# A change to a kernel

A Trainium2 kernel in raw Bass. Each change is traced through the code before it is run; then its result is given, and at the end why.

## The inputs

From the reference program:

~~~python
D_MODEL = 1024
BATCH = 1
SEQ = 512
DEPTH = 2
MIX_WIDTH = D_MODEL // 2
RET_HEADS = 4
RET_V_DIM = MIX_WIDTH // RET_HEADS
RET_QK_DIM = RET_V_DIM // 2
RET_CHUNK = 128
SC_WIDTH = MIX_WIDTH
SC_KERNEL = 3
CF_WIDTH = MIX_WIDTH
CF_KERNEL = 31
N_BRANCH = 3
D_FF = int(round(8 * D_MODEL / 3 / 256)) * 256
FFN_KERNEL = 3
ROPE_BASE = 10000.0
EPS = 1e-6
IN_SIZES = [RET_HEADS * RET_QK_DIM, RET_HEADS * RET_QK_DIM, MIX_WIDTH, MIX_WIDTH,
            SC_WIDTH, SC_WIDTH, SC_WIDTH, CF_WIDTH, CF_WIDTH, N_BRANCH * D_MODEL]
IN_WIDTH = sum(IN_SIZES)
CHUNK = 64
GM_WIDTH = 1024
GM_GROUPS = 4
GM_BLOCK = 128
MLA_HEADS = 8
MLA_NOPE = 128
MLA_ROPE = 64
MLA_VDIM = 128
MLA_QK_DIM = MLA_NOPE + MLA_ROPE
MLA_Q_RANK = 384
MLA_KV_RANK = 256
MLA_WIDTH = MLA_HEADS * MLA_VDIM
ROPE_THETA = 10000.0
Q_BLOCK = 128
LRU_WIDTH = 1280
LRU_BLOCKS = 16
LRU_BW = LRU_WIDTH // LRU_BLOCKS
LRU_C = 8.0
CONV_W = 4
N_IN = sum(IN_SIZES_2)
_drawn_inputs = setup_inputs
def setup_inputs(seed=0):
    out = dict(first_inputs(seed))
    for name, value in second_inputs(seed + 1).items():
        if name != "x":
            out[name + "_2"] = value
    return out
def setup_inputs(seed=0):
    import zlib
    import numpy as np
    out = dict(_drawn_inputs(seed))
    spreads = {}
    factors = {'cf_ln_b': 6.903,
     'pre_norm_g_2': 3.065,
     'gm_ln_g_2': 8.0,
     'gm_ln_b_2': 8.0,
     'gm_bs_2': 7.64,
     'mla_q_norm_g_2': 8.0,
     'mla_kv_norm_g_2': 8.0,
     'lru_conv_b_2': 22.772,
     'lru_b_a_2': 64.0,
     'lru_b_x_2': 64.0,
     'post_norm_g_2': 4.797}
    for name, (base, spread) in spreads.items():
        noise = np.random.default_rng([zlib.crc32(name.encode()), seed]).standard_normal(out[name].shape)
        drawn = base * np.exp(spread * noise) if base else spread * noise
        out[name] = __import__('jax').numpy.asarray(drawn.astype(out[name].dtype))
    for name, factor in factors.items():
        out[name] = (out[name] * factor).astype(out[name].dtype)
    return out
~~~

## The kernel

This version passes the check below. Parts that the changes do not touch are left out, as marked.

~~~python
from contextlib import ExitStack
import concourse.bass as bass
import numpy as np
from concourse import mybir
F32 = mybir.dt.float32
F32R = mybir.dt.float32r
ALU = mybir.AluOpType
ACT = mybir.ActivationFunctionType
AX_X = mybir.AxisListType.X
P = 128
S = 512
NT = S // P
EPS = 1e-6
MLA_SCALE = (128 + 64) ** -0.5
CH = 1024
D1 = {"q": 0, "k": 256, "v": 512, "g": 1024, "sb": 1536, "sc": 2048, "sx": 2560, "ca": 3072, "cb": 3584,
      "gate": 4096}
D2 = {"u": 0, "v": 1024, "za": 2048, "cq": 3072, "ckv": 3456, "kr": 3712, "zb": 3776, "xc": 4800, "zc": 6080,
      "gate": 7360}
NF = 22
def fm(name, arr, layer, ks, cols, row=0):
    return (name, [(arr, layer, row + k * P, P, cols) for k in ks])
def rng(a, n=P):
    return (a, a + n)
FAR = (((1, 0, 32),), ((-1, 64, 64), (1, 0, 64)), ((-1, 112, 16), (1, 0, 16)), ((-1, 64, 64), (1, 0, 64)), ((-1, 96, 32),))
def stacked(j):
    return j % 5 % 2 == 0
# ... lines 28 to 33 stand in the diff
        for c, n in WO:
            out.append((f"{L}/wo{c}{n}", [(w, l, (2 * c + i) * P, P, rng(512 * n, 512)) for i in range(2)]))
    for l in range(2):
        A = "w_in"
        def one(nm, base, j):
            out.append(fm(f"{l}/{nm}{j}", A, l, range(8), rng(base + j * P)))
# ... lines 40 to 68 left out
    for l in range(2):
        A, L = "w_in_2", l + 2
# ... lines 71 to 93 left out
        def proj(nm, w, nk, b):
            def gate(j):
                one(f"gate{nm}_", D2["gate"] + 1024 * b, j)
            def product(j):
                if nk == 8:
                    out.append(fm(f"{L}/pr{nm}_{j}", w, l, range(8), rng(j * P)))
                else:
                    out.append(fm(f"{L}/pr{nm}_{j}", w, l, range(5), rng(j * P)))
                    out.append(fm(f"{L}/pr{nm}_{j}+", w, l, range(5, 10), rng(j * P)))
# ... lines 103 to 105 left out
            for n, j in enumerate(PAIR_J[nm]):
                gate(j)
                gate(j + 1)
                product(2 * n)
                product(2 * n + 1)
            if nm == "b":
# ... lines 112 to 121 stand in the diff
            one("za", D2["za"], j)
        proj("a", "w_proj_a_2", 8, 0)
        for h in range(2):
            for j in range(5 * h, 5 * h + 5):
                one("xc", D2["xc"], j)
            one("zc", D2["zc"], 5 * h)
            for j in range(5 * h, 5 * h + 5):
                out.append((f"{L}/lru{j}", [(w, l, kind, j, "lru") for w in ("lru_w_a_2", "lru_w_x_2")
                                            for kind in ("own", "far")]))
                if j % 5 < 4:
                    one("zc", D2["zc"], j + 1)
# ... lines 133 to 135 left out
def width(chunk):
    return sum(P if p[4] == "lru" else p[4][1] - p[4][0] for p in chunk[1])
def vec_map(items):
    at, out = 0, {}
# ... lines 140 to 143 left out
V1, NV1 = vec_map([("scw", 12), ("cfw", 124), ("cfb", 4),
                   ("lng", 4), ("lnb", 4), ("fcw", 132)])
V2, NV2 = vec_map([("qg", 3), ("kvg", 2), ("cw", 40), ("cb", 10), ("ba", 10), ("bx", 10),
# ... lines 147 to 165 stand in the diff
    if c not in PART:
        return (("lo", c),)
    return ("sums", CHUNKS[c][0][:-2], 3), ("lo", c + 2)
SUMS_AT = {"b": (64, 65, 66, 55), "a": (46, 47, 48, 54), "c": (31, 28, 29, 30)}
def sums_free(name, q):
    L, nm, j = int(name[0]), name[6], int(name[8])
# ... lines 172 to 174 left out
    return {"b": ("done", ("ob", L, 7)), "a": ("gated", L, "b", 7), "c": c}[nm]
SLOT, FURTHER = CH + 64, 16
# ... lines 177 to 196 left out
class Signal:
    value = {}
    def __init__(self, sem, step=1):
        self.sem, self.step, self.n = sem, step, 0
    def up(self, *events):
        self.n += self.step
        for e in events:
            Signal.value[e] = (self.sem, self.n)
        return self.sem, self.step
def at(*event):
    return Signal.value.get(event, (None, 0))
# ... lines 208 to 211 left out
    def wait_ge(self, sem, value):
        pass
# ... lines 214 to 216 left out
    def wait_ge(self, sem, value):
        assert sem is not None and value > 0, "a wait for what nothing signals"
        if self.past.get(id(sem), 0) < value:
            self.past[id(sem)] = value
            self.e.wait_ge(sem, value)
class Banks:
    def __init__(self):
        self.turn, self.held, self.tile, self.of = 0, set(), [None] * 8, {}
    def take(self, key, hold=False):
        while self.turn in self.held:
            self.turn = (self.turn + 1) % 8
        b = self.turn
        self.turn = (b + 1) % 8
        if hold:
            self.held.add(b)
        before, self.tile[b], self.of[key] = self.tile[b], key, b
        return b, before
    def let_go(self, key):
        self.held.discard(self.of[key])
    def take_from(self, key, old, hold=False):
# ... lines 237 to 239 left out
        before, self.tile[b], self.of[key] = self.tile[b], key, b
# ... lines 241 to 247 left out
        for _ in range(n):
# ... lines 249 to 267 left out
    for L in (0, 1):
# ... lines 269 to 274 left out
    for L in (2, 3):
# ... lines 276 to 289 left out
def steps(L, b, n):
    after = [f"{L}/gate{b}_{PAIR_J[b][n + 1]}*{q}" for q in range(3)] if n + 1 < len(PAIR_J[b]) else \
# ... lines 292 to 296 left out
SUM_AT = {"q": (61, 32, 35), "k": (67, 38, 40), "ln": (62, 24, 28)}
# ... lines 298 to 310 left out
def build(nc, x_in, wst, vec, cst, tab, gmb, gains_in, out):
    ctx = ExitStack()
    with ctx:
        def sb(name, shape, dt):
            return ctx.enter_context(nc.sbuf_tensor(name, shape, dt))
        def sem(name):
            return ctx.enter_context(nc.semaphore(name))
# ... lines 318 to 328 left out
        wl = sb("wl", [P, NSP * CH], F32R)
# ... lines 330 to 332 left out
        half, eps = sm[:, 144:152], sm[:, 152:153]
        views = {}
        zeros = nc.alloc_sbuf_tensor_at("zeros", [P, P], F32, offset=base + 4 * 50 * S)[:, :]
        def view(kind, dt, col, n):
            name = f"{kind}{col}_{n}"
            if name not in views:
                views[name] = nc.alloc_sbuf_tensor_at(name, [P, n], dt, offset=base + 4 * col)[:, :]
# ... lines 340 to 345 stand in the diff
            return [(R(hi + k), R(lo + k)) for k in range(n)]
        def xt(t, n):
            return X[:, (2 * t + n) * S:(2 * t + n + 1) * S]
# ... lines 349 to 365 left out
        def mixed(m, lo, dt=F32R):
            name = f"mixed{m}{lo}{'f' if dt == F32 else ''}"
            if name not in views:
                col = NB * S + PLACE[m] + lo * CH
                views[name] = nc.alloc_sbuf_tensor_at(name, [P, CH], dt, offset=base + 4 * col)[:, :]
            return views[name]
        def quarter(hf, a):
            t = slice(256 * hf, 256 * hf + 256)
            return [(R(4 * a + k)[:, t], R(8 + 4 * a + k)[:, t]) for k in range(4)]
        def h_quarter(lo, hf, a):
            h = view("h", F32R, 0, 16 * S)[:, (8 * lo + 4 * a) * S:(8 * lo + 4 * a + 4) * S].bitcast(F32)
            return h.rearrange("p (k s) -> p k s", k=4)[:, :, 256 * hf:256 * hf + 256]
        def combined(m):
# ... lines 379 to 384 stand in the diff
            return [raw[:, (r + q // 2) % NRAW, (S if q else 0):(2 * S if q else S)], t] if q < 3 else [t]
        def stat(t):
# ... lines 387 to 394 left out
        def split_at(c):
            if c in KEPT:
                return tuple(view("r", F32R, i * S, CH) for i in KEPT[c])
            n = RING[c] % NSP * SLOT + (FURTHER if c in PART or CHUNKS[c][0] in IN_HALVES else 0)
            m = RING[c] % NSP * CH
            return wh[:, n:n + CH], wl[:, m:m + CH]
# ... lines 401 to 406 left out
        def vec1(L, name, n=0):
            return vt[:, L % 2, V1[name] + n:]
        def vec2(L, name, n=0):
            return vt[:, L % 2, V2[name] + n:]
        s_raw = [sem(f"s_raw{i}") for i in range(NRAW)]
        s_out = sem("s_out")
        group_done = Signal(sem("s_group_done"))
        hi_cut, lo_cut = (Signal(sem(n)) for n in ("s_hi_cut", "s_lo_cut"))
        act_tile, act_hi, act_square = (Signal(sem(n)) for n in ("s_act_tile", "s_act_hi", "s_act_square"))
        dve_tile, dve_lo, dve_tap, dve_col = (Signal(sem(n)) for n in ("s_dve_tile", "s_dve_lo", "s_dve_tap",
                                                                       "s_dve_col"))
        pool_tile, pool_sum, pool_col = (Signal(sem(n)) for n in ("s_pool_tile", "s_pool_sum", "s_pool_col"))
        signals = [group_done, hi_cut, lo_cut, act_tile, act_hi, act_square, dve_tile, dve_lo, dve_tap,
                   dve_col, pool_tile, pool_sum, pool_col]
# ... lines 421 to 426 stand in the diff
            if name not in loads:
                loads[name] = sem(f"s_{name}")
            Signal.value[("landed", name)] = (loads[name], 16)
            return loads[name], 16
        def lru_tmp(j):
            return F(52 + j % 2), F(66 + j % 3), F(54 + j % 2), F(64 + j % 2)
        banks = Banks()
        def bank(key):
            return ps[:, banks.of[key], :]
        def tensor(e, w):
            def take(key, hold=False):
                b, before = banks.take(key, hold)
                if before is not None:
                    w.wait_ge(*at("free", before))
                return ps[:, b, :]
            def take_from(key, old, hold=False):
                b, before = banks.take_from(key, old, hold)
                w.wait_ge(*at("free", before))
# ... lines 445 to 447 left out
            def three(o, ah, al, bh, bl, start, stop):
                mm(o, ah, bh, start, False)
                mm(o, ah, bl, False, False)
                return mm(o, al, bh, False, stop)
            def weights(name):
                c = NAME[name]
                w.wait_ge(*at("hi", c))
                w.wait_ge(*at("lo", c))
                return split_at(c)
# ... lines 457 to 466 left out
            def slot(name):
                for step in BESIDE.get(NAME[name], ()):
                    small_step(*step)
# ... lines 470 to 526 left out
            def rows_by(B, t, n, ks, xs, h, l, cols, last_k, closes=None):
                ts = slice(t * P, (t + 1) * P)
# ... lines 529 to 531 left out
                ends = (("done", ("y", B, t, n)),) if ks[-1] == last_k else ()
# ... lines 533 to 549 left out
            def boundary(B, xs):
                def rows(ts):
# ... lines 552 to 582 left out
            def after(B, order):
# ... lines 584 to 589 left out
            def gate_proj(L, b, g, p, ys, ready):
# ... lines 591 to 594 left out
                for j in range(8):
# ... lines 596 to 606 left out
                    closes = (("closed", NAME[name]),) if j % 2 else ()
                    last.then_inc(*group_done.up(("done", key), *closes))
# ... lines 609 to 616 left out
            def two_tiles(L, name, between):
                c = NAME[f"{name}*0"]
                first, second, third = (take((name, i)) for i in "abc")
                product(first, name, 0, 0, quarter(0, 0), True).then_inc(*group_done.up(("done", (name, "p1"))))
                for m in "1643":
                    w.wait_ge(*at("mixed_lo", L, m))
                product(second, name, 0, 1, combined("1"), True).then_inc(*group_done.up(("done", (name, "n5")), ("closed", c)))
                product(third, name, 1, 0, quarter(0, 1), True, True).then_inc(*group_done.up(("done", (name, "p2"))))
                w.wait_ge(*at("copied", name, "p1"))
                product(first, name, 1, 1, combined("6")).then_inc(*group_done.up(("done", (name, "u2")), ("closed", c + 1)))
                w.wait_ge(*at("copied", name, "n5"))
                product(second, name, 2, 0, combined("4"), False, True).then_inc(*group_done.up(("done", (name, "p3"))))
                between(0)
                w.wait_ge(*at("copied", name, "u2"))
                product(first, name, 2, 1, combined("3")).then_inc(*group_done.up(("done", (name, "u3")), ("closed", c + 2)))
                between(1)
                w.wait_ge(*at("copied", name, "u3"))
# ... lines 634 to 639 stand in the diff
                    key, n = ("pr", L, b, j), 8 if len(ys) == 8 else 5
                    for k0 in range(ks[0] - ks[0] % n, ks[-1] + 1, n):
                        name = f"{L}/pr{b}_{j}" + ("+" if k0 else "")
                        h, l = weights(name)
                        o = take(key) if ks[0] == 0 and k0 == 0 else bank(key)
# ... lines 645 to 649 left out
                        ends = (("done", key),) if part[-1] == len(ys) - 1 else ()
                        ends += (("closed", NAME[name]),) if part[-1] == k0 + n - 1 else ()
                        if ends:
                            last.then_inc(*group_done.up(*ends))
                whole = range(len(ys))
                cut = len(ys) // 2
# ... lines 656 to 661 stand in the diff
                for n, j in enumerate(PAIR_J[b]):
                    two_tiles(L, f"{L}/gate{b}_{j}", lambda i: some(2 * n + (i > 1), (whole[:cut], whole[cut:], whole)[i]))
                if b == "b":
# ... lines 665 to 667 left out
            def mixer1(L):
# ... lines 669 to 676 left out
                for c in range(4):
                    slot(f"{L}/v{c}")
                    h, l = weights(f"{L}/v{c}")
                    for t in range(NT):
                        ts = slice(t * P, (t + 1) * P)
# ... lines 682 to 685 left out
                        if c == 3:
                            closes = (("closed", NAME[f"{L}/v3"]),) if t == NT - 1 else ()
                            last.then_inc(*group_done.up(("done", ("v", L, t)), *closes))
                        elif t == NT - 1:
                            last.then_inc(*group_done.up(("closed", NAME[f"{L}/v{c}"])))
# ... lines 691 to 729 left out
            def mixer2(L):
# ... lines 731 to 736 left out
                for p in range(2):
                    slot(f"{L}/qr{p}")
                    h, l = weights(f"{L}/qr{p}")
                    for j in range(2):
# ... lines 741 to 744 left out
                        closes = (("closed", NAME[f"{L}/qr{p}"]),) if j else ()
                        last.then_inc(*group_done.up(("done", ("qr", L, 2 * p + j)), *closes))
                for n in range(2):
                    h, l = weights(f"{L}/vb{n}")
                    for t in range(NT):
                        o = take(("vb", L, n, t))
                        ts = slice(t * P, (t + 1) * P)
# ... lines 752 to 755 left out
                        closes = (("closed", NAME[f"{L}/vb{n}"]),) if t == NT - 1 else ()
# ... lines 757 to 782 left out
                def turn(h):
                    for a, ms in enumerate(((0,), (1,), (2, 3))):
# ... lines 785 to 791 left out
                        last.then_inc(*group_done.up(("done", ("pt", L, h, a))))
                def values(h):
                    o = take(("ob", L, h))
                    for a in range(3):
                        w.wait_ge(*at("turned", L, h, a))
                    for t in range(NT):
                        w.wait_ge(*at("vb", L, h // 4, t))
                        last = mm(o[:, t * P:S], F(47 + 4 * (h // 4) + t)[:, (h % 4) * P:(h % 4 + 1) * P],
                                  prob(h % 2)[:, TRI[t]:TRI[t] + S - t * P], t == 0, t == NT - 1)
                    last.then_inc(*group_done.up(("done", ("ob", L, h))))
                def last_gate(some):
# ... lines 803 to 807 left out
                    if some[-1] == 7:
                        last.then_inc(*group_done.up(("done", name), ("closed", NAME[name])))
                heads(0)
                scores(0)
                for h in range(8):
# ... lines 813 to 816 left out
                    if h:
                        values(h - 1)
                    turn(h)
                    if h < 7:
                        scores(h + 1)
# ... lines 822 to 843 stand in the diff
                for j in range(8):
                    if j < 7:
                        for nm in ("u", "za"):
                            tile(f"{L}/{nm}{j + 1}", xs)
                    for m in (j, j + 1) if j % 2 == 0 else ():
                        o = take(("mix", L, m))
                        w.wait_ge(*at("masked", L))
                        for b in range(NT):
# ... lines 852 to 854 left out
                        last.then_inc(*group_done.up(("done", ("mix", L, m))))
                gate_proj2(L, "a", pair(16, 24, 8), ("a_lo", L))
                for hf in range(2):
# ... lines 858 to 860 left out
                    for j in range(5 * hf, 5 * hf + 5):
# ... lines 862 to 864 left out
                        for c, key in ((0, "ra"), (2 * P, "ri")):
# ... lines 866 to 873 left out
                            closes = (("closed", NAME[f"{L}/lru{j}"]),) if key == "ri" else ()
                            last.then_inc(*group_done.up(("done", (key, L, j)), *closes))
# ... lines 876 to 888 left out
            after(0, ("e0", "e1", "t2", "e2", "t3", "e3"))
# ... lines 890 to 894 left out
        def scalar(e, w):
            cut_at = [0]
            def cut(upto):
# ... lines 898 to 905 stand in the diff
                    elif RING[c] >= NSP:
                        w.wait_ge(*at("closed", RING_AT[RING[c] - NSP]))
                    h, _ = split_at(c)
                    if c not in PART:
                        e.copy(h[:, 0:WIDTH[c]], sources(c)[0]).then_inc(*hi_cut.up(("hi", c)))
                        continue
                    for i, f in enumerate(sources(c)):
                        if i or PART[c] == 3:
                            w.wait_ge(*at("sums", CHUNKS[c][0][:-2], PART[c]))
                        e.copy(h[:, i * S:(i + 1) * S], f).then_inc(*hi_cut.up(("hi", c, i)))
            def slot(name):
                cut(NAME[name] + LA)
                for step in BESIDE.get(NAME[name], ()):
                    small_step(*step)
            def small_step(what, L=None, i=None, j=None):
                if what == "tap" and i == 30:
                    w.wait_ge(*at("glu", L, j))
                    w.wait_ge(*at("landed", f"vec{L}"))
                    e.activation(F(20 + j), F(16 + j), ACT.Identity, bias=vec1(L, "cfb", j)[:, 0:1],
                                 scale=vec1(L, "cfw", 31 * j + 30)[:, 0:1]).then_inc(*act_tile.up(("tap", L, 30, j)))
                elif what == "ret_norm":
                    rs = small(2 + i % 2)
                    w.wait_ge(*at("r_shift", L, i))
                    for n in range(NT):
                        ts = slice(n * P, (n + 1) * P)
                        e.activation(F(40 + i)[:, ts], bank(("o", L, i))[:, ts], ACT.Identity, bias=rs[:, 4 + n:5 + n],
                                     scale=rs[:, n:n + 1]).then_inc(*act_tile.up(("r_norm", L, i, n), ("free", ("o", L, i))))
# ... lines 933 to 941 left out
                elif what in ("ln_split", "ln_split2"):
                    second = what[8:]
                    acc, hi, _ = SUM_AT["ln"]
# ... lines 945 to 951 left out
                elif what == "n_split":
                    acc, hi, _ = SUM_AT[i]
# ... lines 954 to 962 left out
                elif what == "n_squares":
                    tiles, acc, tmp, D = ((47, 48, 49), 61, (62, 63), 384) if i == "q" else ((50, 51), 67, (68,), 256)
# ... lines 965 to 1000 left out
            def copied(key, dst, event, *more):
                w.wait_ge(*at("done", key))
                for x in more:
                    w.wait_ge(*x)
                e.copy(dst, bank(key)).then_inc(*act_tile.up(event, ("free", key)))
# ... lines 1006 to 1052 left out
            def gate_sigmoid(L, b, j):
                key = f"{L}/gate{b}_{j}"
                w.wait_ge(*at("done", key))
                w.wait_ge(*at(*gate_free(L, b, j)))
                e.activation(gate_at(L, b, j), bank(key), ACT.Sigmoid).then_inc(
                    *act_tile.up(("gate", L, b, j), ("free", key)))
# ... lines 1059 to 1073 left out
                e.copy(dst, bank((name, i))[:, halves(0)]).then_inc(*act_tile.up(("copied", name, what)))
# ... lines 1075 to 1214 left out
            def mixer2(L):
# ... lines 1216 to 1293 left out
                def turn(h):
                    for a, c in ((1, 384), (2, 384)):
                        key = ("pt", L, h, a)
                        w.wait_ge(*at("done", key))
                        if h > 1:
                            w.wait_ge(*at("done", ("ob", L, h - 2)))
                        e.copy(prob(h % 2)[:, TRI[a]:TRI[a] + c], bank(key)[:, 0:c]).then_inc(
                            *act_tile.up(("turned", L, h, a), ("free", key)))
                heads(0)
                scores(0)
                for h in range(8):
# ... lines 1305 to 1310 left out
                    turn(h)
                    if h < 7:
                        scores(h + 1)
# ... lines 1314 to 1327 stand in the diff
                for j in range(8):
                    if j < 7:
                        for nm in ("u", "za"):
# ... lines 1331 to 1336 left out
                    e.activation(q2, bank(key), ACT.Sigmoid).then_inc(*act_tile.up(("za_gate", L, j)))
# ... lines 1338 to 1342 left out
                for hf in range(2):
                    for t in range(5):
# ... lines 1345 to 1352 left out
                        e.activation(F(16 + t), bank(key), ACT.Identity, bias=vec2(L, "cb", j)[:, 0:1],
                                     scale=vec2(L, "cw", 4 * j + 3)[:, 0:1]).then_inc(*act_tile.up(("xc_tap", L, j, 0)))
# ... lines 1355 to 1429 left out
        def vector(e, w):
# ... lines 1431 to 1449 left out
                        e.tensor_copy(l[0:64, :, 1, :], h[0:64, :, 1, :]).then_inc(*lo_cut.up(("lo", c)))
# ... lines 1451 to 1453 left out
            def slot(name):
                cut(NAME[name] + LA)
                for step in BESIDE.get(NAME[name], ()):
                    small_step(*step)
# ... lines 1458 to 1463 left out
            def small_step(what, L=None, i=None, j=None):
# ... lines 1465 to 1499 left out
                elif what in ("ln_split", "ln_split2"):
                    second = what[8:]
                    acc, hi, lo = SUM_AT["ln"]
                    lo_part(F(acc), R(hi), R(lo), at("ln_hi" + second, L), ("ln_lo" + second, L))
                elif what == "n_split":
                    acc, hi, lo = SUM_AT[i]
# ... lines 1506 to 1657 left out
            def gated(L, b, j):
# ... lines 1659 to 1663 left out
                events = (("gated", L, b, j), ("sum", L, b, j)) if begins else (("prod", L, b, j),)
                e.tensor_tensor(F(M + j) if begins else q, q, bank(key), ALU.mult).then_inc(
                    *dve_tile.up(("free", key), *events))
# ... lines 1667 to 1831 left out
            def mixer2(L):
# ... lines 1833 to 1836 left out
                def after():
# ... lines 1838 to 1937 left out
                def turn(h):
                    key = ("pt", L, h, 0)
                    w.wait_ge(*at("done", key))
                    if h > 1:
                        w.wait_ge(*at("done", ("ob", L, h - 2)))
                    e.tensor_copy(prob(h % 2)[:, TRI[0]:TRI[0] + S], bank(key)).then_inc(
                        *dve_tile.up(("turned", L, h, 0), ("free", key)))
                def values(h):
                    key, z = ("ob", L, h), F(ZB_AT[h])
                    w.wait_ge(*at("done", key))
                    w.wait_ge(*at("z_silu", L, h))
                    e.scalar_tensor_tensor(out=z, in0=z, scalar=0.5, in1=bank(key), op0=ALU.mult, op1=ALU.mult).then_inc(
                        *dve_tile.up(("b_out", L, h), ("free", key)))
# ... lines 1951 to 1954 left out
                for h in range(8):
# ... lines 1956 to 1959 left out
                    if h:
                        values(h - 1)
                    turn(h)
# ... lines 1963 to 1968 left out
                values(7)
                b_lo(7)
# ... lines 1971 to 1979 stand in the diff
                for j in range(8):
                    if j < 7:
# ... lines 1982 to 1984 left out
                    bs = F(45)[:, g * P:(g + 1) * P].unsqueeze(1).to_broadcast([P, NT, P])
                    w.wait_ge(*at("done", key))
                    w.wait_ge(*at("landed", f"ws{L - 2}1"))
                    if j > 2:
                        w.wait_ge(*at("a_hi", L, j - 3))
                    e.tensor_tensor(q[:, :].rearrange("p (b i) -> p b i", b=NT),
                                    bank(key)[:, :].rearrange("p (b i) -> p b i", b=NT), bs, ALU.add).then_inc(
                        *dve_tile.up(("mixed", L, j), ("free", key)))
# ... lines 1993 to 2090 left out
        def gpsimd(e, w):
# ... lines 2092 to 2095 left out
            def small_step(what, L=None, i=None, j=None):
# ... lines 2097 to 2105 left out
                elif what == "ln_sum":
                    acc = F(62)
# ... lines 2108 to 2121 left out
                elif what == "n_squares":
                    acc, tmp = (61, (62, 63)) if i == "q" else (67, (68,))
# ... lines 2124 to 2163 left out
            def sums(name):
                r, t = RAW_OF[NAME[f"{name}*0"]], [F(i) for i in SUMS_AT[name[6]]]
                one, two = raw[:, r % NRAW, :], raw[:, (r + 1) % NRAW, :]
                w.wait_ge(s_raw[r % NRAW], 16 * (r // NRAW + 1))
                w.wait_ge(s_raw[(r + 1) % NRAW], 16 * ((r + 1) // NRAW + 1))
                for q, (a, b) in enumerate(((one[:, 0:S], two[:, 0:S]), (t[0], two[:, S:2 * S]), (two[:, 0:S], two[:, S:2 * S]),
                                            (t[1], one[:, S:2 * S]))):
                    w.wait_ge(*at(*sums_free(name, q)))
                    if q in (1, 3):
                        w.wait_ge(*at("sums", name, q // 2))
                    e.tensor_tensor(t[q], a, b, ALU.add).then_inc(*pool_tile.up(("sums", name, q)))
# ... lines 2175 to 2180 left out
            def mix(L, B):
                A, N = mixed("3", 0, F32), mixed("3", 1, F32)
# ... lines 2183 to 2206 left out
            def add_gated(L, b, js=range(8)):
                M = 48 if L < 2 else 56
                before = {1: 0, 2: 1, "a": "b", "c": "a"}[b]
                for j in js:
                    w.wait_ge(*at("prod", L, b, j))
                    w.wait_ge(*at("sum", L, before, j))
                    events = (("gated", L, b, j), ("sum", L, b, j)) + ((("merged", L, j),) if b in (2, "c") else ())
                    e.tensor_tensor(F(M + j), F(M + j), gate_at(L, b, j), ALU.add).then_inc(*pool_sum.up(*events))
            def mixer1(L):
                if L:
                    w.wait_ge(*at("done", ("y", 2, 3, 1)))
                for i in range(2):
                    e.dma_start(F(52 + i), tab[:, i * S:(i + 1) * S]).then_inc(*landed(f"{('cos', 'sin')[i]}{L}"))
                for h in range(4):
                    e.dma_start(F(54 + h), tab[:, (2 + h) * S:(3 + h) * S]).then_inc(*landed(f"dec{L}{h}"))
                n = NV2 if L else NV
                e.dma_start(vt[:, 1 - L, 0:n], vec[L + 1][:, 0:n]).then_inc(*landed(f"vec{L + 1}"))
# ... lines 2224 to 2239 left out
            def mixer2(L):
                w.wait_ge(*at("done", ("y", L + 2, 3, 1)))
                w.wait_ge(*at("done", ("tr", L + 2, 3, 1)))
                for i in range(2):
                    e.dma_start(F(59 + i), tab[:, i * S:(i + 1) * S]).then_inc(*landed(f"{('cos', 'sin')[i]}{L}"))
                if L == 2:
                    e.dma_start(vt[:, 1, 0:NV2], vec[3][:, 0:NV2]).then_inc(*landed("vec3"))
                save_rows(L + 2)
                small_step("n_squares", L, "q")
                small_step("n_squares", L, "k")
# ... lines 2250 to 2262 stand in the diff
                for j in range(8):
                    q, q2 = F(49 + j % 3), F(52 + j % 2)
                    w.wait_ge(*at("u_mix", L, j))
                    w.wait_ge(*at("za_silu", L, j))
                    e.tensor_tensor(q, q, q2, ALU.mult).then_inc(*pool_tile.up(("a_prod", L, j)))
                for b in "ac":
                    for j in PAIR_J[b]:
                        sums(f"{L}/gate{b}_{j}")
# ... lines 2271 to 2280 left out
        def sync(e, w):
            def rows_in(i):
                e.dma_start(X[:, 2 * i * S:(2 * i + 2) * S], x_in[:, 2 * i * S:(2 * i + 2) * S]).then_inc(*landed(f"x{i}"))
            rows_in(0)
            rows_in(1)
            e.dma_start(ct[:, :], cst).then_inc(*landed("cst"))
# ... lines 2287 to 2300 left out
            def far(L, j):
# ... lines 2302 to 2305 left out
                for g in range(times):
                    dst, row = R(37 + t + (0 if stacked(j) else 10 * g)), tall * g
                    for d, r, n in FAR[t]:
                        last = (g, d) == (times - 1, FAR[t][-1][0])
                        e.dma_start(dst[row:row + n, :].bitcast(F32), R((21, 26)[g % 2] + t + d)[r:r + n, :].bitcast(F32)).then_inc(
                            *far_done[t].up(*((("far", L, j),) if last else ())))
                        row += n
            for c in range(len(RAWS)):
                if c >= NRAW:
                    for event in released(c - NRAW):
                        w.wait_ge(*at(*event))
# ... lines 2317 to 2322 left out
                e.dma_start(raw[:, c % NRAW, 0:width(RAWS[c])], wst[c, :, 0:width(RAWS[c])]).then_inc(s_raw[c % NRAW], 16)
# ... lines 2324 to 2326 left out
                if c == NRAW - 1:
                    e.dma_start(vt[:, 0, :], vec[0]).then_inc(*landed("vec0"))
            for t in range(NT):
# ... lines 2330 to 2332 left out
            w.wait_ge(s_out, 32 * NT)
        programs = ((tensor, nc.tensor), (scalar, nc.scalar), (vector, nc.vector), (gpsimd, nc.gpsimd), (sync, nc.sync))
        for program, _ in programs:
            program(Dry(), DryWaits())
        for s in signals:
            s.n = 0
        banks.__init__()
# ... lines 2340 to 2346 stand in the diff
        d = np.zeros((2, 1280, 1280), np.float32)
        for b in range(16):
            d[:, 80 * b:80 * b + 80, 80 * b:80 * b + 80] = a[w][:, b]
        dense[w] = d
    for n, (_, pieces) in enumerate(chunks):
        c = 0
        for p in pieces:
            if p[4] == "lru":
                w, l, kind, j, _ = p
                of = dense[w][l][:, j * P:(j + 1) * P]
                rows = [of[j * P:(j + 1) * P]]
                if kind == "far":
                    rows = [of[(j + d) * P + r:(j + d) * P + r + m] for d, r, m in FAR[j % 5]] * (4 if stacked(j) else 1)
# ... lines 2360 to 2392 left out
def pack_gains(a):
    out = np.zeros((7, P, 4 * S), np.float32)
    after = [None] + [a[n][l] for l in range(2) for n in ("norm_mix_post", "norm_ffn_post")] + list(a["post_norm_g_2"])
    before = [a[n][l] for l in range(2) for n in ("norm_mix_pre", "norm_ffn_pre")] + list(a["pre_norm_g_2"]) + [None]
# ... lines 2397 to 2411 left out
    return np.eye(P, dtype=np.float32), t.reshape(P, 6 * S)
# ... lines 2413 to 2433 left out
~~~

## The check

Each version is built for the chip and then run in the instruction-level simulator with its race detector on. The run must end, and the outputs must be finite and agree with the reference within bounds. A version can fail by a data race, a semaphore race, a deadlock, NaN or inf, wrong values, a read of memory that it has not written, or a refusal by the build. The simulator fills memory that was never written with NaN and refuses most reads of bytes that still belong to an earlier tile.

## Change 1, to the kernel above

~~~diff
--- before.py
+++ after.py
@@ -28,6 +28,9 @@
 AHEAD = {0: 1, 1: 1, 2: 1}
 PAIR_J = {"b": (3, 5), "a": (2, 4, 6), "c": (2, 4, 6)}
 WO = [(c, n) for c in range(4) for n in range(2)]
+VA_READ = [(0, 0), (0, 1), (0, 2), (0, 3), (1, 2), (1, 3)]
+def va_rows(L, n, c):
+    return (f"{L}/va{n}_{c}", [("w_in_2", L - 2, (2 * c + i) * P, P, rng(D2["v"] + 512 * n, 512)) for i in range(2)])
 def plan():
     out = []
     def output(L, w, l):
@@ -112,10 +115,8 @@
                 gate(7)
             for j in range(2 * len(PAIR_J[nm]), 8):
                 product(j)
-        for n in range(2):
-            for c in range(4):
-                out.append((f"{L}/va{n}_{c}", [(A, l, (2 * c + i) * P, P, rng(D2["v"] + 512 * n, 512))
-                                               for i in range(2)]))
+        for n, c in VA_READ:
+            out.append(va_rows(L, n, c))
         proj("b", "w_proj_b_2", 8, 1)
         for j in range(8):
             one("u", D2["u"], j)
@@ -147,19 +148,26 @@
                    ("lam", 10)])
 NV = max(NV1, NV2)
 RAWS = plan()
+STORED = RAWS + [va_rows(L, 1, c) for L in (2, 3) for c in range(2)]
+ROW_OF = {name: r for r, (name, _) in enumerate(STORED)}
+VA_SUMS = {"va0_3": (1, 2), "va1_3": (3, 4)}
+VA_SUM_AT = {1: (36, 38), 2: (40, 42), 3: (56, 58), 4: (40, 42)}
 PAIRS = [f"{L}/gate{nm}_{j}" for L in (2, 3) for nm in "bac" for j in PAIR_J[nm]]
 def places():
     out, r = [], 0
     while r < len(RAWS):
         name = RAWS[r][0]
         out += [(f"{name}*{q}", r, q) for q in range(4)] if name in PAIRS else [(name, r, None)]
+        for m in VA_SUMS.get(name[2:], ()):
+            out += [(f"{name[0]}/vs{m}_{c}", None, m) for c in range(2)]
         r += 2 if name in PAIRS else 1
     return out
 CHUNKS = places()
 NAME = {name: c for c, (name, _, _) in enumerate(CHUNKS)}
 RAW_OF = [r for _, r, _ in CHUNKS]
-PART = {c: q for c, (_, _, q) in enumerate(CHUNKS) if q is not None}
-WIDTH = [width(RAWS[r]) if q is None else CH // 2 if q == 3 else CH for _, r, q in CHUNKS]
+PART = {c: q for c, (_, r, q) in enumerate(CHUNKS) if r is not None and q is not None}
+VA_SUM = {c: VA_SUM_AT[m][int(name[-1])] for c, (name, r, m) in enumerate(CHUNKS) if r is None}
+WIDTH = [CH if r is None else width(RAWS[r]) if q is None else CH // 2 if q == 3 else CH for _, r, q in CHUNKS]
 NRAW, NSP, LA = 4, 4, 2
 def released(r):
     c = RAW_OF.index(r) if r in RAW_OF else RAW_OF.index(r - 1)
@@ -340,6 +348,8 @@
             return views[name]
         def F(i, n=1):
             return view("f", F32, i * S, n * S)
+        def va_at(t, n):
+            return F(32 + 2 * t, 2)[:, n * S:(n + 1) * S]
         def R(i):
             return view("h", F32R, 0, 16 * S)[:, i * S:(i + 1) * S] if i < 16 else view("r", F32R, i * S, S)
         def pair(hi, lo, n):
@@ -379,6 +389,8 @@
             return [tuple(mixed(m, lo)[:, 256 * k:256 * k + 256] for lo in range(2)) for k in range(4)]
         def sources(c):
             r, q = RAW_OF[c], PART.get(c)
+            if c in VA_SUM:
+                return [F(VA_SUM[c], 2)]
             if q is None:
                 return [raw[:, r % NRAW, 0:WIDTH[c]]]
             t = F(SUMS_AT[CHUNKS[c][0][6]][q])
@@ -421,6 +433,8 @@
         swap_done = [Signal(sem(f"s_swap{r}"), 16) for r in range(5)]
         spread_done = {r: Signal(sem(f"s_spread{r}"), 16) for r in (0, 2)}
         far_done = [Signal(sem(f"s_far{t}"), 16) for t in range(5)]
+        va_sum = {(m, c): Signal(sem(f"s_va_sum{m}_{c}"), 16) for m in (1, 2, 3) for c in range(2)}
+        signals += list(va_sum.values())
         signals += swap_done + list(spread_done.values()) + far_done
         loads = {}
         def landed(name):
@@ -634,6 +648,35 @@
                 product(first, name, 3, 0, quarter(1, 1), False, True).then_inc(
                     *group_done.up(("done", (name, "c21")), ("closed", c + 3)))
                 between(2)
+            def va_product(L, acc, rows, chunks, what, xs, start=False, stop=False, after=None):
+                names = [f"{L}/{rows}{c}" for c in chunks]
+                keys = [("va", L, acc, t) for t in range(2)]
+                if start:
+                    for key in keys:
+                        take(key)
+                def half(n, t):
+                    h, l = split_at(NAME[names[n]])
+                    if after and n == 0:
+                        w.wait_ge(*at("copied", "va", L, after, t))
+                    for i in range(2):
+                        k, ts = 2 * n + i, slice(t * P, (t + 1) * P)
+                        last = three(bank(keys[t]), xs[k][0][:, ts], xs[k][1][:, ts], h[:, i * S:(i + 1) * S],
+                                     l[:, i * S:(i + 1) * S], start and k == 0, stop and k == 3)
+                    ends = (("done", ("va", L, what, t)),) if n else ()
+                    ends += (("closed", NAME[names[n]]),) if t else ()
+                    if ends:
+                        last.then_inc(*group_done.up(*ends))
+                if what == "u3":
+                    for name in names:
+                        weights(name)
+                    for t in range(2):
+                        for n in range(2):
+                            half(n, t)
+                    return
+                for n in range(2):
+                    weights(names[n])
+                    for t in range(2):
+                        half(n, t)
             def gate_proj2(L, b, ys, ready):
                 xs = pair(0, 8, 8)
                 def some(j, ks, halved=False):
@@ -656,6 +699,7 @@
                 if b == "b":
                     banks.let_go(f"{L}/gateb_1")
                     banks.let_go(f"{L}/gateb_2")
+                    banks.turn = banks.of["va", L, "c", 0]
                 else:
                     for j in range(2):
                         tile(f"{L}/gate{b}_{j}", xs)
@@ -822,22 +866,14 @@
                     else:
                         last_gate(range(6, 8))
                 values(7)
-                for n in range(2):
-                    o = [take(("va", L, n, t)) for t in range(NT)]
-                    for c in range(4):
-                        name = f"{L}/va{n}_{c}"
-                        h, l = weights(name)
-                        for t in range(NT):
-                            ts = slice(t * P, (t + 1) * P)
-                            for i in range(2):
-                                k = 2 * c + i
-                                last = three(o[t], R(k)[:, ts], R(8 + k)[:, ts], h[:, i * S:(i + 1) * S],
-                                             l[:, i * S:(i + 1) * S], k == 0, k == 7)
-                            closes = (("closed", NAME[name]),) if t == NT - 1 else ()
-                            if c == 3:
-                                last.then_inc(*group_done.up(("done", ("va", L, n, t)), *closes))
-                            elif closes:
-                                last.then_inc(*group_done.up(*closes))
+                va_product(L, "a", "va0_", (0, 1), "p1", quarter(0, 0), True)
+                va_product(L, "c", "va0_", (2, 3), "p2", quarter(0, 1), True, True)
+                w.wait_ge(*at("mixed_lo", L, "3"))
+                va_product(L, "b", "vs1_", (0, 1), "n5", combined("1"), True)
+                va_product(L, "a", "vs2_", (0, 1), "u2", combined("6"), after="p1")
+                va_product(L, "b", "va1_", (2, 3), "p3", combined("4"), False, True, after="n5")
+                va_product(L, "a", "vs3_", (0, 1), "u3", combined("3"), after="u2")
+                va_product(L, "a", "vs4_", (0, 1), "c21", quarter(1, 1), False, True, after="u3")
                 gate_proj2(L, "b", pair(16, 24, 8), ("b_lo", L))
                 for nm in ("u", "za"):
                     tile(f"{L}/{nm}0", xs)
@@ -898,8 +934,10 @@
                 while cut_at[0] <= min(upto, len(CHUNKS) - 1):
                     c = cut_at[0]
                     cut_at[0] += 1
-                    r = RAW_OF[c] + PART.get(c, 0) // 2
-                    if PART.get(c) != 3:
+                    if c in VA_SUM:
+                        w.wait_ge(*at("va_summed", CHUNKS[c][0]))
+                    elif PART.get(c) != 3:
+                        r = RAW_OF[c] + PART.get(c, 0) // 2
                         w.wait_ge(s_raw[r % NRAW], 16 * (r // NRAW + 1))
                     if c in KEPT:
                         w.wait_ge(*at(*KEPT_FROM[c]))
@@ -1314,14 +1352,36 @@
                     else:
                         gate_head(7)
                 b_hi(7)
-                for n in range(2):
-                    for c in range(4):
-                        slot(f"{L}/va{n}_{c}")
-                    for t in range(NT):
-                        copied(("va", L, n, t), F(32 + 2 * t, 2)[:, n * S:(n + 1) * S], ("va", L, n, t))
-                    if n == 0:
-                        gate_sigmoid(L, "b", 1)
-                        gate_sigmoid(L, "b", 2)
+                def va_kept(acc, what, t, dst, *events):
+                    w.wait_ge(*at("done", ("va", L, what, t)))
+                    e.copy(dst, bank(("va", L, acc, t))).then_inc(*act_tile.up(("copied", "va", L, what, t), *events))
+                slot(f"{L}/va0_0")
+                slot(f"{L}/va0_1")
+                gate_sigmoid(L, "b", 1)
+                gate_sigmoid(L, "b", 2)
+                slot(f"{L}/va0_2")
+                for t in range(2):
+                    va_kept("a", "p1", t, va_at(t, 0))
+                slot(f"{L}/va0_3")
+                slot(f"{L}/vs1_0")
+                slot(f"{L}/vs1_1")
+                for t in range(2):
+                    va_kept("b", "n5", t, va_at(2 + t, 1))
+                slot(f"{L}/vs2_0")
+                slot(f"{L}/vs2_1")
+                for t in range(2):
+                    va_kept("a", "u2", t, va_at(t, 1))
+                slot(f"{L}/va1_2")
+                slot(f"{L}/va1_3")
+                slot(f"{L}/vs3_0")
+                slot(f"{L}/vs3_1")
+                for t in range(2):
+                    va_kept("a", "u3", t, va_at(2 + t, 0))
+                slot(f"{L}/vs4_0")
+                slot(f"{L}/vs4_1")
+                for t in range(2):
+                    w.wait_ge(*at("va", L, 1, 2 + t))
+                    va_kept("a", "c21", t, va_at(2 + t, 0), ("va", L, 0, 2 + t), ("free", ("va", L, "a", t)))
                 gate_proj2(L, "b")
                 for nm in ("u", "za"):
                     slot(f"{L}/{nm}0")
@@ -1971,9 +2031,27 @@
                 w.wait_ge(*at("landed", f"ws{L - 2}0"))
                 e.memset(F(44)[64:128, :].rearrange("p (g i) -> p g i", g=4)[:, :, 0:64], 0.0).then_inc(
                     *dve_tile.up(("masked", L)))
-                for n_ in range(2):
-                    for c in range(4):
-                        slot(f"{L}/va{n_}_{c}")
+                for name in ("va0_0", "va0_1", "va0_2", "va0_3", "vs1_0"):
+                    slot(f"{L}/{name}")
+                for t in range(2):
+                    w.wait_ge(*at("copied", "va", L, "p1", t))
+                    w.wait_ge(*at("done", ("va", L, "p2", t)))
+                    e.tensor_tensor(va_at(t, 0), va_at(t, 0), bank(("va", L, "c", t)), ALU.add).then_inc(
+                        *dve_tile.up(("va", L, 0, t), ("free", ("va", L, "c", t))))
+                for name in ("vs1_1", "vs2_0", "vs2_1", "va1_2", "va1_3"):
+                    slot(f"{L}/{name}")
+                for t in range(2):
+                    w.wait_ge(*at("copied", "va", L, "u2", t))
+                    w.wait_ge(*at("done", ("va", L, "p3", t)))
+                    e.tensor_tensor(va_at(t, 1), bank(("va", L, "b", t)), va_at(t, 1), ALU.subtract).then_inc(
+                        *dve_tile.up(("va", L, 1, t), ("free", ("va", L, "b", t))))
+                slot(f"{L}/vs3_0")
+                slot(f"{L}/vs3_1")
+                for t in range(2):
+                    w.wait_ge(*at("copied", "va", L, "u3", t))
+                    e.tensor_tensor(va_at(2 + t, 1), va_at(2 + t, 1), va_at(2 + t, 0), ALU.subtract).then_inc(
+                        *dve_tile.up(("va", L, 1, 2 + t)))
+                    slot(f"{L}/vs4_{t}")
                 gate_proj2(L, "b")
                 for nm in ("u", "za"):
                     slot(f"{L}/{nm}0")
@@ -2250,13 +2328,39 @@
                 for r in (4, 0, 1, 2, 3):
                     roped(L, r, 59)
                 mix(L, L + 2)
+                def va_load(m, c, row):
+                    e.dma_start(F(VA_SUM_AT[m][c], 2), wst[ROW_OF[f"{L}/{row}"], :, :]).then_inc(
+                        *va_sum[m, c].up(("va_begun", L, m, c)))
+                def va_add(m, c, row, after, event):
+                    w.wait_ge(*at(*after))
+                    e.dma_start(F(VA_SUM_AT[m][c], 2), wst[ROW_OF[f"{L}/{row}"], :, :], accum_op=ALU.add).then_inc(
+                        *va_sum[m, c].up(event))
+                w.wait_ge(*at("done", ("kn", L, 7)))
+                va_load(1, 0, "va0_0")
+                va_load(1, 1, "va0_1")
+                va_load(2, 0, "va0_0")
                 w.wait_ge(*at("done", ("s", L, 7, 3)))
+                va_load(2, 1, "va0_1")
+                for c in range(2):
+                    va_add(1, c, f"va1_{c}", ("va_begun", L, 1, c), ("va_summed", f"{L}/vs1_{c}"))
                 for i in range(2):
+                    e.dma_start(F(44 + i), gmb[L - 2, :, (4 + i) * S:(5 + i) * S]).then_inc(*landed(f"ws{L - 2}{i}"))
+                for c in range(2):
+                    va_add(2, c, f"va1_{c}", ("va_begun", L, 2, c), ("va_two", L, c))
+                w.wait_ge(*at("done", ("ob", L, 6)))
+                va_load(3, 0, "va1_0")
+                va_load(3, 1, "va1_1")
+                for c in range(2):
+                    va_add(2, c, f"va1_{c + 2}", ("va_two", L, c), ("va_summed", f"{L}/vs2_{c}"))
+                for c in range(2):
+                    va_add(3, c, f"va1_{c + 2}", ("va_begun", L, 3, c), ("va_summed", f"{L}/vs3_{c}"))
+                for c in range(2):
+                    va_add(2, c, f"va0_{c + 2}", ("lo", NAME[f"{L}/vs2_{c}"]), ("va_summed", f"{L}/vs4_{c}"))
+                sums(f"{L}/gateb_3")
+                for i in range(2):
+                    w.wait_ge(*at("lo", NAME[f"{L}/vs4_{i}"]))
                     e.dma_start(F(40 + 2 * i, 2), gmb[L - 2, :, 2 * i * S:(2 * i + 2) * S]).then_inc(
                         *landed(f"ln{L - 2}{i}"))
-                for i in range(2):
-                    e.dma_start(F(44 + i), gmb[L - 2, :, (4 + i) * S:(5 + i) * S]).then_inc(*landed(f"ws{L - 2}{i}"))
-                sums(f"{L}/gateb_3")
                 sums(f"{L}/gateb_5")
                 for i in range(4):
                     small_step("layer_norm", L, i)
@@ -2340,7 +2444,7 @@
         for program, engine in programs:
             program(engine, Waits(engine))
 def pack_weights(a):
-    chunks = plan()
+    chunks = STORED
     out = np.zeros((len(chunks), P, CH), np.float32)
     dense = {}
     for w in ("lru_w_a_2", "lru_w_x_2"):
~~~

### Trace

**1. Hunks in order.**
- `VA_READ`, `va_rows`: chunk names for the v projection; `va1_0` and `va1_1` leave the read plan.
- `plan`: six va chunks instead of eight.
- `STORED`, `ROW_OF`, `VA_SUMS`, `VA_SUM_AT`, `places`, `PART`, `VA_SUM`, `WIDTH`: eight sum chunks per layer, held in F36-39, F40-43 and F56-59.
- `va_at`, `sources`: views.
- `va_sum`: six semaphores, step 16.
- `va_product`, tensor `mixer2`: seven products in PSUM tiles a, b, c (two banks each); `banks.turn` reset.
- Scalar `cut` and `mixer2`: new waits, copies, earlier gate sigmoids.
- Vector `mixer2`: three combining loops.
- Gpsimd: loads, accumulating DMAs, later ln and `sums`.
- `pack_weights`: packs `STORED`.

**2. Chunk table.** With i0 = va0_0, `places` emits va0_0, va0_1, va0_2, va0_3 (i0-3), vs1_0, vs1_1 (4, 5), vs2 (6, 7), va1_2, va1_3 (8, 9), vs3 (10, 11), vs4 (12, 13), then gateb_3*0 (14). The key `name[2:]` equals "va0_3" or "va1_3", so both triggers fire. Tensor consumes in the same order. `RAW_OF` is None for sums; printed users are `sources` (returns before using r), `cut` (branches on `VA_SUM` first), `released` (looks up integers) and `sums` (gate chunks). `WIDTH` is 1024 and `F(k, 2)` is 1024 wide, so the copy shapes match.

**3. Stored rows.** Does `wst` hold va1_0 and va1_1? `chunks = STORED` appends them for L = 2 and 3, and `ROW_OF` indexes that list. The sync loop still covers only `len(RAWS)`. Closed.

**4. Algebra.** Write B11 = va0_0/1, B21 = va0_2/3, B12 = va1_0/1, B22 = va1_2/3. The DMAs give vs1 = B11+B12, vs2 = vs1+B22, vs3 = B12+B22, vs4 = vs2+B21. The existing gate `sums` build the same four: one0+two0, +two1, two0+two1, +one1. `two_tiles` pairs them with the same operands: comb1·q0, comb6·q1, comb4·B22, comb3·q2, quarter(1,1)·q3. The outputs are C11 = p1+p2; C12 = (n5 and p3 in b) − u2; C22 = n5 − u3; C21 = u3 plus the vs4 product. The code does `va_at(t,0)+c`, `b−va_at(t,1)`, `va_at(2+t,1)−va_at(2+t,0)`, and copies a. These agree with the sign-changed Winograd form, provided `combined` holds A21−A22, that minus A11, A12 plus the latter, and A11−A21; `mix` is left out.

**5. PSUM groups.** `start and k == 0` opens a, c, b once per bank; later products pass start False, so they add where the bits are set. Can tensor write a while scalar reads it? `after` makes half(0,t) wait `copied ... after` for each t: p1 before u2, u2 before u3, u3 before c21, n5 before p3. c gets its DVE read after `done p2`, with no later product into c. The first DVE read of b follows `done p3`. One PSUM operand per DVE instruction is legal. Closed.

**6. Bank reuse.** Six takes with gateb_1 and gateb_2 held fill the other six banks. Each `take` waits the former tile's free. Every new tile gets a free: c and b from DVE, a from the c21 copy. After `let_go`, `turn` goes to c0, freed early.

**7. Ring of four, look-ahead two.** Does a cycle form?
- Scalar slot(va0_2) cuts 4, needing closed(0) and vs1_0 summed; p1 closes 0.
- Scalar slot(vs1_0) cuts 6, needing closed(2) by p2, and vs2_0 summed by gpsimd, whose chain needs `done ob 6` and earlier DMAs.
- Vector reaches lo 6 in its slot(vs1_0), before any combining; lo 7 follows the p1+c add. So vs2 lo permits the vs4 accumulate.
- Hi 10 needs closed(6) by u2, which needs `copied p1`; scalar made it before slot(va0_3).
- Hi 12 needs closed(8) by p3, which needs `copied n5`, made before slot(vs2_0).
- Scalar slot(vs4_0) cuts 14, needing closed(10) by u3 and `sums` q0. Gpsimd reaches `sums(gateb_3)` after the vs4 accumulates, which wait only lo 6 and 7. Raw rows for gateb_3/4 need lo of va0_2 and va0_3.
- Scalar then waits ("va",L,1,2+t); vector's subtract needs `copied u3`. Its slot(vs4_0) needs hi 14, already issued by scalar.
In the `u3` branch t runs outside n; closed comes at half(0,1) and half(1,1), so both slots are released. No cycle appears.

**8. Accumulating DMAs.** The Trainium skill warns that an accumulate reads its destination and writes later, so the earlier DMA must have landed. Each `va_add` waits the same (m,c) Signal: m=2 runs 16, 32, 48, 64. The last also waits lo of vs2_c; lo follows hi, so both readers are finished. Each in-flight slot has its own semaphore. The skill ties accumulation to DMAs from GpSimd, and these are issued there. At L=3 the counts continue from 64 (m=2) or 32.

**9. Memory reuse.** vs1 in F36-39 is overwritten by n5 (F37, F39) after `done n5`, hence after hi and lo. u3 goes to F36/F38 later still. c21 overwrites them after the subtract. The ln load into F40-43 waits lo of vs4_0 and vs4_1. F56-59 is later written by gated b, after tensor used vs3.

**10. First writes to those tiles.** `SUM_AT` gives q lo at 35, k hi at 38, k lo at 40; the load waits `done kn 7`, the last key head, and va_load(2,1) waits the final score as ln did. That qn of head 7 precedes kn, and that F56-59 is idle after ob 6 although turn(7) follows it, depends on omitted `heads`, `prob` and score lines. No printed line contradicts it.

**11. Remaining waits.** Tensor waits only mixed_lo "3" before n5. `mix` uses the "3" tiles as scratch A and N, which suggests 3 is finished last; the event's issue place is omitted. The layer-norm reader is omitted; ("va",L,0,2+t) now comes after ("va",L,1,2+t), so it must wait on the former, and both names are signalled.

**12. Weighing.** No printed line yields a fault. The riskiest access is the vs4 accumulate over live vs2 tiles, closed by `("lo", NAME[f"{L}/vs2_{c}"])`. The residual risk is a race on F56-59 or in the layer norm. The forecast is a pass.

Verdict before the run: it passes the check (chance of passing: 71 in 100).

### Result

The version passed the check. It also gave the right result on a Trainium2 chip.

## Why change 1 passed

A near version read memory that it had not written, or went out of bounds:

~~~text
RuntimeError: Attempt to read data for sbuf tensor f16384_1024_143 (id: 109) accessed memory that's potentially conflicting with
  - f16384_512_179 (line 347, 
~~~

From that version to this one (the hunks that bear on the fault; 3 others are left out):

~~~diff
--- before.py
+++ after.py
@@ -349,4 +349,6 @@
         def F(i, n=1):
             return view("f", F32, i * S, n * S)
+        def va_at(t, n):
+            return F(32 + 2 * t, 2)[:, n * S:(n + 1) * S]
         def R(i):
             return view("h", F32R, 0, 16 * S)[:, i * S:(i + 1) * S] if i < 16 else view("r", F32R, i * S, S)
@@ -1353,5 +1355,5 @@
                 def va_kept(acc, what, t, dst, *events):
                     w.wait_ge(*at("done", ("va", L, what, t)))
-                    e.copy(F(dst), bank(("va", L, acc, t))).then_inc(*act_tile.up(("copied", "va", L, what, t), *events))
+                    e.copy(dst, bank(("va", L, acc, t))).then_inc(*act_tile.up(("copied", "va", L, what, t), *events))
                 slot(f"{L}/va0_0")
                 slot(f"{L}/va0_1")
@@ -1360,14 +1362,14 @@
                 slot(f"{L}/va0_2")
                 for t in range(2):
-                    va_kept("a", "p1", t, 32 + 2 * t)
+                    va_kept("a", "p1", t, va_at(t, 0))
                 slot(f"{L}/va0_3")
                 slot(f"{L}/vs1_0")
                 slot(f"{L}/vs1_1")
                 for t in range(2):
-                    va_kept("b", "n5", t, 37 + 2 * t)
+                    va_kept("b", "n5", t, va_at(2 + t, 1))
                 slot(f"{L}/vs2_0")
                 slot(f"{L}/vs2_1")
                 for t in range(2):
-                    va_kept("a", "u2", t, 33 + 2 * t)
+                    va_kept("a", "u2", t, va_at(t, 1))
                 slot(f"{L}/va1_2")
                 slot(f"{L}/va1_3")
@@ -2035,5 +2037,5 @@
                     w.wait_ge(*at("copied", "va", L, "p1", t))
                     w.wait_ge(*at("done", ("va", L, "p2", t)))
-                    e.tensor_tensor(F(32 + 2 * t), F(32 + 2 * t), bank(("va", L, "c", t)), ALU.add).then_inc(
+                    e.tensor_tensor(va_at(t, 0), va_at(t, 0), bank(("va", L, "c", t)), ALU.add).then_inc(
                         *dve_tile.up(("va", L, 0, t), ("free", ("va", L, "c", t))))
                 for name in ("vs1_1", "vs2_0", "vs2_1", "va1_2", "va1_3"):
~~~

The place most easily broken is which tensor handle writes the v tiles. The layer norm's reads lie in left-out lines, but the kernel before the change stored each tile through the double-width view: `F(32 + 2 * t, 2)[:, n * S:(n + 1) * S]`. Winograd products now fill those halves one at a time. `va_at`, which returns `F(32 + 2 * t, 2)[:, n * S:(n + 1) * S]`, keeps every copy, add and subtract on that same handle.

The near version wrote the same bytes through single views, such as `e.copy(F(dst), ...)` with `32 + 2 * t`, and `F(32 + 2 * t)` in the add. `F` names a view by column and width, so tile 32 starts at column 32 · 512 = 16384. `F(32)` is `f16384_512` and `F(32, 2)` is `f16384_1024`, the two stems in the message. The read through the 1024-wide view met bytes that belonged to the 512-wide one and was refused; likely the layer norm read. The rule is the checker's: it refuses most reads of bytes that still belong to another tensor, even where addresses and order agree.

The v-sum chunks in 36 to 39 also use `F(VA_SUM[c], 2)`, so `va_at(2 + t, n)` shares their handle.

The trace in hindsight. The forecast was right, but no step examined the handle rule. Step 2 saw only that "`F(k, 2)` is 1024 wide" and step 9 checked only order of reuse, so the point where the near version broke stayed open.

Step 8 is false in "Each `va_add` waits the same (m,c) Signal" and "The last also waits lo". The fourth m=2 operation waits only `("lo", NAME[f"{L}/vs2_{c}"])`; its predecessor's landing is covered because scalar's cut waits `va_summed` for vs2 before hi. That lo follows hi rests on left-out lines. The counts 16, 32, 48, 64 hold.

Steps 4, 10 and 11 leaned on left-out lines of `mix`, `heads` and the layer norm. The pass settles those doubts for the checker.

To carry over. When a change writes parts of an SBUF region through overlapping views, check that each later read uses the handle that last wrote those bytes; the simulator's ownership goes by tensor, not by address alone.
